# A change to a kernel

A Trainium2 kernel in raw Bass. Each change is traced through the code before it is run; then its result is given, and at the end why.

## The inputs

From the reference program:

~~~python
D_MODEL = 1024
BATCH = 1
SEQ = 512
DEPTH = 2
CTX_LEN = 256
GRID_W = 64
DIFF_HEADS = 4
DIFF_HEAD_DIM = 64
DIFF_WIDTH = DIFF_HEADS * 2 * DIFF_HEAD_DIM
POOL_WINDOWS = (2, 4, 8, 16)
POOL_GROUPS = 4
POOL_WIDTH = 512
POOL_GROUP_DIM = POOL_WIDTH // POOL_GROUPS
NAT_HEADS = 8
NAT_HEAD_DIM = 64
NAT_WIDTH = NAT_HEADS * NAT_HEAD_DIM
WIN_ROWS = 8
WIN_COLS = 16
N_BRANCHES = 3
IN_COLS = 3 * DIFF_WIDTH + POOL_WIDTH + 3 * NAT_WIDTH + N_BRANCHES * D_MODEL
D_FF = 4 * D_MODEL
Q_BLOCK = 128
ROPE_BASE = 10000.0
NORM_EPS = 1e-6
kernel_name = "hybrid_gated_diffattn_pool_natten_block"
_drawn_inputs = setup_inputs
def setup_inputs(seed: int = 0) -> dict:
    key = jax.random.key(seed)
    ks = jax.random.split(key, 24)
    def nrm(k, shape, std):
        return jax.random.normal(k, shape, jnp.float32) * std
    dh = DIFF_HEAD_DIM
    return {
        "x": nrm(ks[0], (BATCH, SEQ, D_MODEL), 1.0),
        "c": nrm(ks[1], (BATCH, D_MODEL), 1.0),
        "ctx": nrm(ks[2], (BATCH, CTX_LEN, D_MODEL), 1.0),
        "c_ctx": nrm(ks[3], (D_MODEL,), 1.0),
        "w_ada": nrm(ks[4], (DEPTH, D_MODEL, 6 * D_MODEL), 0.5 * D_MODEL ** -0.5),
        "b_ada": nrm(ks[5], (DEPTH, 6 * D_MODEL), 0.01),
        "g_mix": 1.0 + nrm(ks[6], (DEPTH, D_MODEL), 0.05),
        "g_mlp": 1.0 + nrm(ks[7], (DEPTH, D_MODEL), 0.05),
        "w_in": nrm(ks[8], (DEPTH, D_MODEL, IN_COLS), D_MODEL ** -0.5),
        "lambda_q1": nrm(ks[9], (DEPTH, dh), 0.1),
        "lambda_k1": nrm(ks[10], (DEPTH, dh), 0.1),
        "lambda_q2": nrm(ks[11], (DEPTH, dh), 0.1),
        "lambda_k2": nrm(ks[12], (DEPTH, dh), 0.1),
        "g_subln": 1.0 + nrm(ks[13], (DEPTH, 2 * dh), 0.05),
        "pool_w": nrm(ks[14], (DEPTH, POOL_GROUPS, POOL_GROUP_DIM, POOL_GROUP_DIM), POOL_GROUP_DIM ** -0.5),
        "pool_scale": 1.0 + nrm(ks[15], (DEPTH, POOL_WIDTH), 0.1),
        "nat_rpb": nrm(ks[16], (DEPTH, NAT_HEADS, 2 * WIN_ROWS - 1, 2 * WIN_COLS - 1), 0.1),
        "w_branch": nrm(ks[17], (DEPTH, N_BRANCHES, DIFF_WIDTH, D_MODEL), DIFF_WIDTH ** -0.5),
        "w_out": nrm(ks[18], (DEPTH, D_MODEL, D_MODEL), D_MODEL ** -0.5),
        "w_mlp1": nrm(ks[19], (DEPTH, D_MODEL, D_FF), D_MODEL ** -0.5),
        "w_mlp2": nrm(ks[20], (DEPTH, D_FF, D_MODEL), D_FF ** -0.5),
        "g_final": 1.0 + nrm(ks[21], (D_MODEL,), 0.05),
    }
def setup_inputs(seed=0):
    import zlib
    import numpy as np
    out = dict(_drawn_inputs(seed))
    spreads = {}
    factors = {'g_mix': 3.927,
     'lambda_q1': 8.0,
     'lambda_k1': 8.0,
     'lambda_q2': 8.0,
     'lambda_k2': 7.026,
     'g_subln': 6.471,
     'pool_scale': 2.786,
     'nat_rpb': 8.0}
    for name, (base, spread) in spreads.items():
        noise = np.random.default_rng([zlib.crc32(name.encode()), seed]).standard_normal(out[name].shape)
        drawn = base * np.exp(spread * noise) if base else spread * noise
        out[name] = __import__('jax').numpy.asarray(drawn.astype(out[name].dtype))
    for name, factor in factors.items():
        out[name] = (out[name] * factor).astype(out[name].dtype)
    return out
~~~

## The kernel

This version passes the check below. Parts that the changes do not touch are left out, as marked.

~~~python
import math
from contextlib import ExitStack
import concourse.bass as bass
from concourse import mybir
ALU = mybir.AluOpType
ACT = mybir.ActivationFunctionType
F32 = mybir.dt.float32
F32R = mybir.dt.float32r
AX_X = mybir.AxisListType.X
P = 128
DEPTH = 2
D = 1024
KC = D // P
SEQ, CTX = 512, 256
TOK = SEQ + CTX
# ... lines 16 to 23 left out
RING = 4
UNIT = 1024
ADA_UNITS = 6 * D // P
ADA_FIRST = 20
# ... lines 28 to 33 left out
        self.handle, self.known, self.count, self.seen = handle, known, 0, {}
    def made(self, key=None, by=1):
# ... lines 36 to 38 left out
    def after(self, key):
        return self.known.get(key, 1)
# ... lines 41 to 49 left out
class Plan:
    def __init__(self):
# ... lines 52 to 58 left out
        self.first, self.tile0, self.ada0, self.event0, self.kinds = {}, {}, {}, {}, {}
        self.tile_event, self.tile_unit, self.unit_event = [], [], []
        ada = event = 0
        for name, l, kinds in self.phases:
# ... lines 63 to 75 left out
def hybrid_block(nc, a, out, known):
    plan = Plan()
    FIRST, TILE, UNITS = plan.first, plan.tile0, plan.units
    with ExitStack() as ctx:
# ... lines 80 to 94 left out
        h_hi = at("h_hi", [KC, TOK], F32R, H0)
        h_lo = at("h_lo", [KC, TOK], F32R, H0 + KC * TOK * 4)
# ... lines 97 to 131 left out
        ada_rows = at("ada_rows", [2, P], F32, C0 - 8 * P)
        vec_rows = at("vec_rows", [2, P], F32, WK0 + 20 * TOK)
        hid = [(at(f"hid_hi{i}", [KC, TOK], F32R, o), at(f"hid_lo{i}", [KC, TOK], F32R, o + KC * TOK * 4),
                at(f"hid_f{i}", [KC, TOK], F32, o + KC * TOK * 4)) for i, o in enumerate((QK0, V0))]
        off = [C0]
        def const(name, shape, dt=F32):
            n = 1
# ... lines 139 to 145 stand in the diff
        mask = const("mask", [640])
        mods = const("mods", [DEPTH, 6, KC, 2])
        coef = const("coef", [DEPTH, 2, KC, 2])
        vecs = const("vecs", [66])
# ... lines 150 to 155 stand in the diff
        lam_e = const("lam_e", [DEPTH, 2])
        neg_lam = const("neg_lam", [DEPTH])
        g_sub = const("g_sub", [DEPTH])
        neg_max = const("neg_max", [4])
        total = const("total", [4])
        rtotal = const("rtotal", [4])
        assert off[0] <= nc.sbuf_usable_end, (off[0], nc.sbuf_usable_end)
        G_MIX, G_MLP, G_FIN, P_SC, G_SUB, COND = 0, 16, 32, 40, 48, 50
        ps = ctx.enter_context(nc.psum_tensor("ps", [P, 8, 512], F32))
        psf = ps[:, :, :].rearrange("p b n -> p (b n)")
        count = Counter(nc, ctx, known)
        consts_in = count("consts_in")
        x_in = count("x_in")
        vecs_in = count("vecs_in")
        lam_loaded = count("lam_loaded")
# ... lines 171 to 176 stand in the diff
        lam_exp = count("lam_exp")
        rope_in = count("rope_in")
        bias_in = count("bias_in")
        pw_in = count("pw_in")
        unit_in = [count(f"unit_in{i}") for i in range(RING)]
        hi_made = count("hi_made")
        lo_made = count("lo_made")
        tile_made = count("tile_made")
# ... lines 185 to 200 left out
        act_lo = count("act_lo")
# ... lines 202 to 223 left out
        for name, l, kinds in plan.phases:
# ... lines 225 to 228 left out
        def wait_tile(eng, tau):
            eng.wait_ge(tile_made.handle, plan.tile_event[tau])
        def wait_lo(eng, u, i=None):
            sem, v0 = (first_lo, u + 1) if u < ADA_FIRST else (lo_made, u + 1 - ADA_FIRST)
            eng.wait_ge(sem.handle, v0 if i is None else i * RING + v0)
# ... lines 234 to 241 left out
        def nat_items(l):
            items = []
            for c in range(WC):
                for g in range(4):
                    kind = 0 if g == 0 else 2 if g == 3 else 1
# ... lines 247 to 260 left out
        def _(sp):
            sp.dma_start(ident[:, :], a["c_ident"]).then_inc(consts_in.handle, 16)
# ... lines 263 to 272 left out
            for u in range(RING):
                sp.dma_start(raw[:, u, :].rearrange("p (k n) -> p k n", k=KC),
                             a["w_ada"][0].rearrange("(k p) n -> p k n", p=P)[:, :, P * u:P * u + P]).then_inc(unit_in[u].handle, 16)
# ... lines 276 to 282 left out
            def load(u, src, rows, i=None):
                wait_lo(sp, u - RING, i)
                dst = raw[:, u % RING, :].rearrange("p (k n) -> p k n", k=rows)
                sp.dma_start(dst, src).then_inc(unit_in[u % RING].handle, 16)
            def cols(w, j, n=P):
                return w.rearrange("(k p) n -> p k n", p=P)[:, :, bass.ts(j, n)]
            for name, l, kinds in plan.phases:
                u0, n = FIRST[name, l], len(kinds)
                w = None
                if name in ("in_a", "in_n", "in_p"):
                    c0 = {"in_a": IN_A, "in_n": IN_N, "in_p": IN_P}[name]
                    w = a["w_in"][l][:, c0:c0 + kinds.count("g") * P]
                elif name == "out":
                    w = a["w_out"][l]
                elif name.startswith("up"):
                    g = int(name[-1])
                    w = a["w_mlp1"][l][:, g * D:(g + 1) * D]
                elif name.startswith("down"):
                    g = int(name[-1])
                    w = a["w_mlp2"][l][g * D:(g + 1) * D, :]
                elif name == "ada":
                    pass
                else:
                    b = int(name[-1])
                    wg = a["w_in"][l][:, IN_G + b * D:IN_G + (b + 1) * D]
                    for half in range(2):
                        for j in range(4):
                            load(u0 + 6 * half + j, cols(wg, 4 * half + j), KC)
                        for j in range(2):
                            load(u0 + 6 * half + 4 + j, cols(a["w_branch"][l, b], 2 * half + j, 256), WC)
                    continue
                if name == "in_a" and l:
                    sp.wait_ge(tile_made.handle, plan.tile_event[TILE["down2", l - 1] + 7])
                    sp.dma_start(cos[:, :], a["c_cos"]).then_inc(rope_in.handle, 16)
                    sp.dma_start(sin[:, :], a["c_sin"]).then_inc(rope_in.handle, 16)
                ada_l, ada_c = divmod(plan.ada0[name, l], ADA_UNITS)
# ... lines 319 to 326 stand in the diff
                        load(u0 + j, source(j), KC)
                with sp.Fori(0, (n - f) // RING) as i:
                    for j in range(f, f + RING):
                        load(u0 + j, source(j, i), KC, i)
                if name == "in_n":
                    sp.wait_ge(biased.handle, biased.after(("clear", l)))
                    for cl in range(16):
                        k0, k1 = max(0, cl - 7), min(32, cl + 24)
                        src = bass.AP(a["nat_rpb"].tensor, a["nat_rpb"].offset + l * 8 * 15 * 31 + k0 + 7 - cl,
                                      [[8 * 31, 8], [31, 64], [1, k1 - k0]])
                        sp.dma_start(bias_raw[8 * cl:8 * cl + 8, :, :, k0:k1].rearrange("p r h c -> p (r h) c"), src).then_inc(bias_in.handle, 16)
                if name == "in_p":
# ... lines 339 to 346 left out
        def _(pool):
            with pool.Fori(0, (UNITS - ADA_FIRST) // RING) as i:
                for s in range(RING):
                    pool.wait_ge(hi_made.handle, i * RING + (ADA_FIRST + s + 1))
                    nc.gpsimd.tensor_tensor(w_lo[:, s, :], raw[:, s, :], w_hi[:, s, :], ALU.subtract).then_inc(lo_made.handle, 1)
        @block.scalar
        def _(act):
            def split_hi(u, tiles=None):
                if isinstance(u, int):
                    if u >= UNITS:
                        return
                    act.wait_ge(unit_in[u % RING].handle, 16 * (u // RING + 1))
                    if u >= RING:
                        act.wait_ge(tile_made.handle, plan.unit_event[u - RING])
                    s = u % RING
                nc.scalar.activation(w_hi[:, s, :], raw[:, s, :], ACT.Copy).then_inc(hi_made.handle, 1)
            def split_hi_loop(i, u, t):
                s = u % RING
                act.wait_ge(unit_in[s].handle, i * 16 + 16 * (u // RING + 1))
                act.wait_ge(tile_made.handle, i * RING + t)
                nc.scalar.activation(w_hi[:, s, :], raw[:, s, :], ACT.Copy).then_inc(hi_made.handle, 1)
            def take_ada(u, A, i=None):
                act.wait_ge(tile_made.handle, plan.unit_event[u] if i is None else i * RING + plan.unit_event[u])
                if A >= 2:
                    act.wait_ge(ada_turned.handle, A - 1 if i is None else i * 2 + (A - 1))
                nc.scalar.copy(ada_rows[0:4, A % 2, :], ps[0:4, 4 + A % 2, 0:P]).then_inc(ada_taken.handle, 1)
            def stream(name, l, body):
                kinds = plan.kinds[name, l]
                n, u0, t0, A0 = len(kinds), FIRST[name, l], plan.event0[name, l], plan.ada0[name, l]
# ... lines 376 to 401 left out
            def norm_act(l, which, n):
# ... lines 403 to 406 left out
                for c in range(KC):
                    act.wait_ge(affine.handle, affine.after((l, which, c)))
                    nc.scalar.activation(h_hi[:, c, 0:n], h_f[:, c, 0:n], ACT.Copy).then_inc(act_hi.handle, act_hi.made(("h", l, which, c)))
# ... lines 410 to 418 left out
            for l in range(DEPTH):
# ... lines 420 to 435 left out
                def turn_out_a(i):
# ... lines 437 to 442 left out
                    nc.scalar.copy(probsT_a[:, i // 2 % 2, 0:nb, e:e + P], ps[:, 4, 0:nb * P]).then_inc(turn_a.handle, turn_a.made(("a", l, i)))
                def take_oa(p):
                    h, q0, _ = items[2 * p]
                    act.wait_ge(pv_made.handle, pv_made.after(("pv", l, p)))
                    nc.scalar.copy(o_f[:, h, q0:q0 + 2 * P], ps[:, 6, 0:2 * P]).then_inc(o_out.handle, o_out.made(("a", l, p)))
# ... lines 448 to 472 left out
                def gates(name):
                    u0, t0 = FIRST[name, l], TILE[name, l]
# ... lines 475 to 499 left out
                def exp_n(s):
                    i, hh = subs[s]
                    c, q0, kind, k0, k1, tiles = nitems[i]
# ... lines 503 to 506 left out
                    nc.scalar.activation(probs_n[:, s % 3, 0:w], ps[:, s % 3, 0:w], ACT.Exp, bias=neg_max[:, s % 4:s % 4 + 1],
                                         accum_out=total[:, s % 4:s % 4 + 1]).then_inc(exp_made.handle, exp_made.made(("n", l, s)))
# ... lines 509 to 542 left out
                for g in range(4):
                    t0 = TILE[f"up{g}", l]
                    def relu(j):
                        wait_tile(act, t0 + j)
                        nc.scalar.activation(hid[g % 2][2][:, j, 0:n], tile_ps(t0 + j, n), ACT.Relu
                                             ).then_inc(tile_a.handle, tile_a.made(("tile", t0 + j)))
                    stream(f"up{g}", l, relu)
                    nxt = (DEPTH, 2, SEQ) if l == DEPTH - 1 else (l + 1, 0, TOK)
                    stream(f"down{g}", l, (lambda j: squares(*nxt, [j - 1] if j else [])) if g == 3 else None)
# ... lines 552 to 554 left out
        def _(pe):
            def product(tau, s, hi, lo, n, kc=KC, col=0, width=P, ready=None):
                for c in range(kc):
                    if ready:
                        ready(c)
                    wh = w_hi[:, s, c * width + col:c * width + col + P]
                    wl = w_lo[:, s, c * width + col:c * width + col + P]
                    for step, (w, act_) in enumerate(((wh, hi), (wh, lo), (wl, hi))):
                        for t0, t1 in segs(n):
                            m = pe.matmul(psf[:, 1024 * (tau % 2) + t0:1024 * (tau % 2) + t1], lhsT=w, rhs=act_[:, c, t0:t1],
                                          start=c == 0 and step == 0, stop=c == kc - 1 and step == 2)
                return m
            def tile(tau, *args, **kw):
                u = plan.tile_unit[tau]
                wait_taken(pe, tau)
                wait_lo(pe, u)
                product(tau, u % RING, *args, **kw).then_inc(tile_made.handle, 1)
            def ada(u, A, i=None):
                if A >= 2:
                    pe.wait_ge(ada_taken.handle, A - 1 if i is None else i * 2 + (A - 1))
                wait_lo(pe, u, i)
                s, bank = u % RING, 4 + A % 2
                for c in range(KC):
# ... lines 578 to 588 stand in the diff
                tok = n_tok if callable(n_tok) else lambda j: n_tok
                peel = RING if per == RING else 2 * RING
                turn = None
                for j in range(peel):
                    g, A = kinds[:j].count("g"), kinds[:j].count("a")
                    if kinds[j] == "a":
                        ada(u0 + j, A0 + A)
                        turn = A
# ... lines 597 to 605 stand in the diff
                v0 = tk.after(("tile", t0 + WC - 2))
                by = max(1, tk.after(("tile", t0 + WC - 1)) - v0)
                with pe.Fori(0, (n - peel) // RING) as i:
                    for j in range(peel, peel + RING):
                        g, A = kinds[:j].count("g"), kinds[:j].count("a")
                        if kinds[j] == "a":
                            ada(u0 + j, A0 + A, i)
                            turn = A
                        else:
                            pe.wait_ge(tk.handle, i * (per * by) + (v0 + (g - WC) * by))
# ... lines 616 to 622 stand in the diff
            pe.transpose(ps[:, 5, 192:192 + 96], vec_rows[0:96, 1, :], ident[0:96, 0:96]).then_inc(turned.handle, turned.made("vec1"))
            pe.wait_ge(setup.handle, setup.after("lam_pr"))
            pe.matmul(ps[:, 6, 0:2 * DEPTH], lhsT=ones[0:DH, :], rhs=lam_pr[0:DH, :, :].rearrange("p a b -> p (a b)"), start=True, stop=True
                      ).then_inc(turned.handle, turned.made("lam"))
            pe.wait_ge(setup.handle, setup.after("cond"))
# ... lines 628 to 634 stand in the diff
                        if c >= 2:
                            pe.wait_ge(turn_v.handle, turn_v.after(("x", c - 2)))
# ... lines 637 to 647 stand in the diff
            def h_ready(l, which):
                def ready(c):
                    pe.wait_ge(act_lo.handle, act_lo.after(("h", l, which, c)))
                return ready
            def values(l, tiles, key):
                for j, (t0, nk) in enumerate(tiles):
                    if j < 2:
                        last = taker[TILE[key, l] + 11]
                        pe.wait_ge(last.handle, last.after(("tile", TILE[key, l] + 11)))
                    else:
                        pe.wait_ge(turn_v.handle, turn_v.after((key, l, j - 2)))
                    for c in range(WC):
                        m = pe.transpose(ps[0:nk, 4 + j % 2, P * c:P * c + P], v_f[:, c, t0:t0 + nk], ident[:, :])
                    m.then_inc(turned.handle, turned.made((key, l, j)))
            for l in range(DEPTH):
                n = toks(l)
                mean_squares(l, 0, TOK)
                phase_loop("in_a", l, TOK if n == TOK else (lambda j: n if j < WC else TOK), h_hi, h_lo, h_ready(l, 0))
                values(l, V_TILES_A, "in_a")
# ... lines 667 to 677 left out
                def turn_pa(i):
# ... lines 679 to 685 left out
                    else:
                        pe.wait_ge(turn_v.handle, turn_v.after(("in_a", l, 5)))
                    for b in range(nb):
                        mm = pe.transpose(ps[:, 4 + b // 4, P * (b % 4):P * (b % 4) + P], probs_a[:, i % 2, 0, P * b:P * b + P], ident[:, :])
# ... lines 690 to 694 left out
                def weighted_a(p):
# ... lines 696 to 699 left out
                        pe.wait_ge(turn_v.handle, turn_v.after(("a", l, 2 * p + 1)))
# ... lines 701 to 707 stand in the diff
                    mm.then_inc(pv_made.handle, pv_made.made(("pv", l, p)))
# ... lines 709 to 726 left out
                def branch(name, hi, lo, ready):
                    t0 = TILE[name, l]
                    for half in range(2):
                        for j in range(4):
# ... lines 731 to 733 left out
                            tile(t0 + 8 * half + j, h_hi, h_lo, n)
                        for j in range(2):
                            for e in range(2):
                                tile(t0 + 8 * half + 4 + 2 * j + e, hi, lo, n, kc=WC, col=P * e, width=2 * P,
                                     ready=ready if half + j + e == 0 else None)
                branch("branch0", o_hi, o_lo, lambda c: pe.wait_ge(act_lo.handle, act_lo.after(("o", l, c))))
                phase_loop("in_n", l, TOK if n == TOK else (lambda j: n if j < WC else TOK), h_hi, h_lo, None)
                values(l, V_TILES_N, "in_n")
                nitems = nat_items(l)
                subs = [(i, hh) for i in range(len(nitems)) for hh in range(2)]
                def scores_n(s):
                    i, hh = subs[s]
                    c, q0, kind, k0, k1, tiles = nitems[i]
# ... lines 747 to 750 left out
                    if loc:
                        pe.matmul(ps[:, s % 3, 0:loc], lhsT=q[lo_:hi_, c, q0:q0 + P], rhs=k[lo_:hi_, c, k0:k1], start=True, stop=True)
                    pe.matmul(ps[:, s % 3, loc:loc + CTX], lhsT=q[lo_:hi_, c, q0:q0 + P], rhs=k[lo_:hi_, c, SEQ:TOK],
                              start=True, stop=True).then_inc(scores_made.handle, scores_made.made(("n", l, s)))
                def turn_pn(s):
# ... lines 756 to 760 left out
                    else:
                        pe.wait_ge(turn_v.handle, turn_v.after(("in_n", l, 6)))
                    for b, (j, off_, nk) in enumerate(tiles):
                        mm = pe.transpose(ps[0:nk, 4 + s % 2, P * b:P * b + P], probs_n[:, s % 3, off_:off_ + nk], ident[:, :])
                    mm.then_inc(turned.handle, turned.made(("n", l, s)))
                def weighted_n(s):
                    i, hh = subs[s]
                    c, q0, kind, k0, k1, tiles = nitems[i]
                    pe.wait_ge(turn_a.handle, turn_a.after(("n", l, s)))
# ... lines 770 to 776 stand in the diff
                                       rhs=probsT_n[0:nk, s % 2, b, :], start=b == 0, stop=b == len(tiles) - 1)
# ... lines 778 to 786 left out
                branch("branch2", o_hi, o_lo, lambda c: pe.wait_ge(act_lo.handle, act_lo.after(("on", l, per_c * c + per_c - 1))))
                phase_loop("in_p", l, n, h_hi, h_lo, None)
                pe.wait_ge(pw_in.handle, 16 * (l + 1))
                for g in range(WC):
                    pe.wait_ge(pooled_s.handle, pooled_s.after((l, g, "p")))
# ... lines 792 to 798 stand in the diff
                    mm.then_inc(pool_made.handle, pool_made.made((l, g)))
                branch("branch1", ob_hi, o_lo, lambda c: pe.wait_ge(act_lo.handle, act_lo.after(("ob", l, c))))
                phase_loop("out", l, n, m_hi, m_lo, lambda c: pe.wait_ge(act_lo.handle, act_lo.after(("m", l, c))))
# ... lines 802 to 813 stand in the diff
                    if i * 2 + e >= 2:
                        pi, pe_ = divmod(i * 2 + e - 2, 2)
                        pe.wait_ge(turn_v.handle, turn_v.after(("y", pi, pe_)))
                    for c in range(4 * e, 4 * e + 4):
                        pe.wait_ge(normed.handle, normed.after(("fin", c)))
                        mm = pe.transpose(ps[:, 4 + e, P * (c % 4):P * (c % 4) + P], x[:, c, P * i:P * i + P], ident[:, :])
                    mm.then_inc(turned.handle, turned.made(("y", i, e)))
        @block.vector
        def _(dve):
# ... lines 823 to 829 left out
            V.tensor_copy(vecs[:, :], ps[:, 5, 64:130]).then_inc(setup.handle, setup.made("vecs0"))
# ... lines 831 to 848 left out
                                ).then_inc(setup.handle, setup.made("lam"))
# ... lines 850 to 864 stand in the diff
                    V.tensor_copy(square_sum[0][:, :], square[0][:, 0, :]).then_inc(square_v.handle, square_v.made((0, 0, c)))
# ... lines 866 to 868 left out
                                    ).then_inc(square_v.handle, square_v.made((0, 0, c)))
# ... lines 870 to 877 stand in the diff
                V.tensor_tensor(dst, got[:, :, 0:2], dst, ALU.add).then_inc(collected.handle, collected.made())
# ... lines 879 to 884 stand in the diff
                    V.scalar_tensor_tensor(out=coef[:, l, w, :, s], in0=mods[:, l, 3 * w + 1, :, s], scalar=1.0,
# ... lines 886 to 890 left out
            collect("ada", 0)
# ... lines 892 to 900 left out
            def rsqrt_v(y, mean, t, key, scale=1.0):
                V.scalar_tensor_tensor(out=t, in0=mean, scalar=EPS / scale, in1=y, op0=ALU.add, op1=ALU.mult
                                       ).then_inc(rsq_v.handle, rsq_v.made((key[0] + "1", *key[1:])))
# ... lines 904 to 908 left out
            def norm_v(l, which, n):
# ... lines 910 to 916 left out
                def lo(c):
                    dve.wait_ge(act_hi.handle, act_hi.after(("h", l, which, c)))
                    V.tensor_tensor(h_lo[:, c, 0:n], h_f[:, c, 0:n], h_hi[:, c, 0:n], ALU.subtract
                                    ).then_inc(act_lo.handle, act_lo.made(("h", l, which, c)))
# ... lines 921 to 929 left out
            def plain(tau, dst, n, scale=None):
                wait_tile(dve, tau)
                if scale is None:
# ... lines 933 to 950 left out
            def values_v(l, tiles, key):
                for j, (t0, nk) in enumerate(tiles):
                    dve.wait_ge(turned.handle, turned.after((key, l, j)))
                    V.tensor_copy(v[0:nk, j, :], ps[0:nk, 4 + j % 2, :]).then_inc(turn_v.handle, turn_v.made((key, l, j)))
            for l in range(DEPTH):
                n = toks(l)
                norm_v(l, 0, TOK)
                t0 = TILE["in_a", l]
                dve.wait_ge(rope_in.handle, 32 * (l + 1))
                for j in range(12):
                    nt = n if j < WC else TOK
                    if j < 8:
# ... lines 963 to 968 stand in the diff
                items = diff_items(l)
                def max_a(i):
                    h, q0, (k0, k1) = items[i]
                    for m in range(2):
                        s = (2 * i + m) % 4
                        dve.wait_ge(scores_made.handle, scores_made.after(("a", l, i, m)))
                        V.tensor_reduce(neg_max[:, s:s + 1], psf[:, 1024 * m:1024 * m + k1 - k0], AX_X, ALU.max, negate=True
                                        ).then_inc(max_made.handle, max_made.made(("a", l, i, m)))
                def combine(i):
# ... lines 978 to 980 left out
                    V.reciprocal(rtotal[:, s:s + 2], total[:, s:s + 2]).then_inc(rsum.handle, rsum.made(("a", l, i)))
                    dve.wait_ge(rsum.handle, rsum.after(("a", l, i)))
                    V.tensor_scalar(rtotal[:, s + 1:s + 2], rtotal[:, s + 1:s + 2], neg_lam[:, l:l + 1], None, ALU.mult
                                    ).then_inc(rsum.handle, rsum.made())
                    V.tensor_scalar(probs_a[:, i % 2, 0, 0:w], probs_a[:, i % 2, 0, 0:w], rtotal[:, s:s + 1], None, ALU.mult
                                    ).then_inc(rsum.handle, rsum.made(("a0", l, i)))
                    dve.wait_ge(rsum.handle, rsum.after(("a0", l, i)))
                    V.scalar_tensor_tensor(out=probs_a[:, i % 2, 0, 0:w], in0=probs_a[:, i % 2, 1, 0:w], scalar=rtotal[:, s + 1:s + 2],
                                           in1=probs_a[:, i % 2, 0, 0:w], op0=ALU.mult, op1=ALU.add
                                           ).then_inc(probs_made.handle, probs_made.made(("a", l, i)))
                def turn_out_v(i):
                    h, q0, (k0, k1) = items[i]
                    if k0 == 0:
# ... lines 994 to 997 left out
                        V.tensor_copy(probsT_a[:, i // 2 % 2, 4:6, e:e + P], ps[:, 5, 0:2 * P].rearrange("p (b q) -> p b q", b=2)
# ... lines 999 to 1006 left out
                def lo_oa(h):
                    dve.wait_ge(act_hi.handle, act_hi.after(("oa", l, h)))
                    V.tensor_tensor(o_lo[:, h, 0:n], o_f[:, h, 0:n], o_hi[:, h, 0:n], ALU.subtract
                                    ).then_inc(act_lo.handle, act_lo.made(("o", l, h)))
# ... lines 1011 to 1029 left out
                def mix(name, b):
                    t0 = TILE[name, l]
                    def lo(c):
                        dve.wait_ge(act_hi.handle, act_hi.after(("m", l, c)))
                        V.tensor_tensor(m_lo[:, c, 0:n], m_f[:, c, 0:n], m_hi[:, c, 0:n], ALU.subtract
                                        ).then_inc(act_lo.handle, act_lo.made(("m", l, c)))
                    for c in range(KC):
# ... lines 1037 to 1048 left out
                        if b == 1 and c:
                            lo(c - 1)
                    if b == 1:
                        lo(KC - 1)
                mix("branch0", 0)
                t0 = TILE["in_n", l]
                dve.wait_ge(tile_v.handle, tile_v.after(("tile", TILE["branch0", l] + 15)))
                V.memset(bias_raw[:, :, :, :], 0.0).then_inc(biased.handle, biased.made(("clear", l)))
                for j in range(12):
# ... lines 1058 to 1063 stand in the diff
                nitems = nat_items(l)
                subs = [(i, hh) for i in range(len(nitems)) for hh in range(2)]
# ... lines 1066 to 1075 left out
                def max_n(s):
                    i, hh = subs[s]
                    c, q0, kind, k0, k1, tiles = nitems[i]
                    loc = k1 - k0
                    dve.wait_ge(scores_made.handle, scores_made.after(("n", l, s)))
                    if loc:
                        if s % (len(subs) // WC) == 0:
                            dve.wait_ge(biased.handle, biased.after(("bm", l, c)))
                        V.tensor_tensor(ps[:, s % 3, 0:loc], ps[:, s % 3, 0:loc], bias[:, hh, MASKO[kind]:MASKO[kind] + loc], ALU.add
                                        ).then_inc(biased.handle, biased.made(("s", l, s)))
                        dve.wait_ge(biased.handle, biased.after(("s", l, s)))
                    V.tensor_reduce(neg_max[:, s % 4:s % 4 + 1], ps[:, s % 3, 0:loc + CTX], AX_X, ALU.max, negate=True
                                    ).then_inc(max_made.handle, max_made.made(("n", l, s)))
                def divide_n(s):
                    i, hh = subs[s]
                    c, q0, kind, k0, k1, tiles = nitems[i]
                    w = k1 - k0 + CTX
                    dve.wait_ge(exp_made.handle, exp_made.after(("n", l, s)))
                    V.reciprocal(rtotal[:, s % 4:s % 4 + 1], total[:, s % 4:s % 4 + 1]).then_inc(rsum.handle, rsum.made(("n", l, s)))
                    dve.wait_ge(rsum.handle, rsum.after(("n", l, s)))
                    V.tensor_scalar(probs_n[:, s % 3, 0:w], probs_n[:, s % 3, 0:w], rtotal[:, s % 4:s % 4 + 1], None, ALU.mult
                                    ).then_inc(probs_made.handle, probs_made.made(("n", l, s)))
                def o_lo_n(i):
                    c, q0 = nitems[i][:2]
                    dve.wait_ge(act_hi.handle, act_hi.after(("on", l, i)))
                    V.tensor_tensor(o_lo[:, c, q0:q0 + P], ps[:, o_bank(i), 0:P], o_hi[:, c, q0:q0 + P], ALU.subtract
                                    ).then_inc(act_lo.handle, act_lo.made(("on", l, i)))
# ... lines 1103 to 1113 left out
                t0 = TILE["in_p", l]
# ... lines 1115 to 1119 left out
                for g in range(WC):
# ... lines 1121 to 1123 left out
                        V.tensor_copy(u_pad[:, g, SEQ + 3 * UPAD:SEQ + 3 * UPAD + CTX], tile_ps(tau, TOK, SEQ)
                                      ).then_inc(pooled_s.handle, pooled_s.made())
# ... lines 1126 to 1131 stand in the diff
                    w = 2 << g
                    src = u_pad[:, g, :]
# ... lines 1134 to 1170 left out
                if l == 0:
                    collect("in_p", 0)
                    half_gate(0)
                    coefficients(0, 1)
                for g in range(WC):
                    b = 2048 + 1024 * (g % 2)
                    dve.wait_ge(act_hi.handle, act_hi.after(("ob", l, g)))
                    V.scalar_tensor_tensor(out=o_lo[:, g, 0:n], in0=psf[:, b:b + n], scalar=vecs[:, P_SC + WC * l + g:P_SC + WC * l + g + 1],
                                           in1=ob_hi[:, g, 0:n], op0=ALU.mult, op1=ALU.subtract
                                           ).then_inc(act_lo.handle, act_lo.made(("ob", l, g)))
                mix("branch1", 1)
                def residual(name, six, norm=None):
                    t0 = TILE[name, l]
                    for c in range(KC):
                        if norm and c:
                            square_add(*norm[:2], c - 1, norm[2])
                        wait_tile(dve, t0 + c)
                        for s, (a0, a1) in enumerate(segs(n)):
# ... lines 1189 to 1194 stand in the diff
                for g in range(4):
                    hh_, hl_, hf_ = hid[g % 2]
                    for c in range(KC):
                        dve.wait_ge(tile_a.handle, tile_a.after(("tile", TILE[f"up{g}", l] + c)))
                        V.tensor_tensor(hf_[:, c, 0:n], hf_[:, c, 0:n], hf_[:, c, 0:n], ALU.mult).then_inc(hid_s.handle, hid_s.made(("sq", l, g, c)))
                        dve.wait_ge(hid_s.handle, hid_s.after(("sq", l, g, c)))
                        V.tensor_copy(hh_[:, c, 0:n], hf_[:, c, 0:n]).then_inc(hid_s.handle, hid_s.made(("hi", l, g, c)))
# ... lines 1202 to 1207 stand in the diff
                    residual(f"down{g}", 5, norm)
                    if norm:
                        square_add(*norm[:2], KC - 1, norm[2])
                    dve.wait_ge(tile_v.handle, tile_v.after(("tile", TILE[f"down{g}", l] + 7)))
                    if l == 0 and g < 2:
                        collect(f"down{g}", 0)
# ... lines 1214 to 1218 left out
            for i in range(4):
                for e in range(2):
                    dve.wait_ge(turned.handle, turned.after(("y", i, e)))
                    V.tensor_copy(x_rows[:, i, 512 * e:512 * e + 512], ps[:, 4 + e, :]).then_inc(turn_v.handle, turn_v.made(("y", i, e)))
        return count.counted()
_FLAT = ("b_ada", "g_mix", "g_mlp", "g_final", "pool_scale", "g_subln", "c", "c_ctx")
_INS = ("x", "c", "ctx", "c_ctx", "w_ada", "b_ada", "g_mix", "g_mlp", "w_in", "lambda_q1", "lambda_k1", "lambda_q2", "lambda_k2",
# ... lines 1226 to 1237 left out
    for kind, g, o, c0 in ((0, 0, MASKO[0], 0), (1, 1, MASKO[1], 8), (2, 3, MASKO[2], 40)):
# ... lines 1239 to 1273 left out
~~~

## The check

Each version is built for the chip and then run in the instruction-level simulator with its race detector on. The run must end, and the outputs must be finite and agree with the reference within bounds. A version can fail by a data race, a semaphore race, a deadlock, NaN or inf, wrong values, a read of memory that it has not written, or a refusal by the build. The simulator fills memory that was never written with NaN and refuses most reads of bytes that still belong to an earlier tile.

## Change 1, to the kernel above

~~~diff
--- before.py
+++ after.py
@@ -139,7 +139,7 @@
             for s in shape:
                 n *= s
             t = at(name, shape, dt, off[0])
-            off[0] += (n * 4 + 31) // 32 * 32
+            off[0] += (n * 4 + 15) // 16 * 16
             return t
         ident = const("ident", [P])
         ones = const("ones", [P])
@@ -150,6 +150,7 @@
         edge = const("edge", [4, 2, 8])
         cond_hl = const("cond_hl", [KC, 4], F32R)
         cond_t = const("cond_t", [KC, 2])
+        ada_cols = const("ada_cols", [ADA_FIRST, 4])
         eps = const("eps", [1])
         lam_in = const("lam_in", [DEPTH, 4])
         lam_pr = const("lam_pr", [DEPTH, 2])
@@ -171,6 +172,7 @@
         setup = count("setup")
         ada_taken = count("ada_taken")
         ada_turned = count("ada_turned")
+        ada_out = count("ada_out")
         collected = count("collected")
         first_lo = count("first_lo")
         silu_t = count("silu_t")
@@ -319,8 +321,10 @@
                 per = {"a": kinds[:RING].count("a"), "g": kinds[:RING].count("g")}
                 def source(j, i=None):
                     kind = kinds[j]
-                    c = kinds[:j].count(kind) + (ada_c if kind == "a" else 0)
-                    return cols(a["w_ada"][ada_l] if kind == "a" else w, c if i is None else i * per[kind] + c)
+                    c = kinds[:j].count(kind)
+                    if kind == "a":
+                        return cols(a["w_ada"][ada_l], ada_c + c if i is None else i * per[kind] + (ada_c + c))
+                    return w.rearrange("(k p) n -> p k n", p=P)[:, :, bass.ds(P * c if i is None else i * (per[kind] * P) + P * c, P)]
                 f = RING if u0 < ADA_FIRST + RING else 0
                 if u0 == ADA_FIRST:
                     for j in range(f):
@@ -578,11 +582,12 @@
                     pe.matmul(ps[0:4, bank, 0:P], lhsT=cond_hl[:, c, :], rhs=w_hi[:, s, P * c:P * c + P], start=c == 0, stop=False)
                     m = pe.matmul(ps[0:2, bank, 0:P], lhsT=cond_hl[:, c, 0:2], rhs=w_lo[:, s, P * c:P * c + P], start=False, stop=c == KC - 1)
                 m.then_inc(tile_made.handle, 1)
-            def turn_ada(A, j, i=None):
+            def turn_ada(A, i=None):
                 pe.wait_ge(ada_taken.handle, A + 1 if i is None else i * 2 + (A + 1))
-                o = ps[:, 6, 4 * j:4 * j + 4] if i is None else ps[:, 6, bass.ds(i * 8 + 4 * j, 4)]
-                pe.transpose(o, ada_rows[0:4, A % 2, :], ident[0:4, 0:4]).then_inc(ada_turned.handle, 1)
-            def phase_loop(name, l, n_tok, hi, lo, ready, before_turn=None):
+                if A >= 2:
+                    pe.wait_ge(ada_out.handle, A - 1 if i is None else i * 2 + (A - 1))
+                pe.transpose(ps[:, 6 + A % 2, 0:4], ada_rows[0:4, A % 2, :], ident[0:4, 0:4]).then_inc(ada_turned.handle, 1)
+            def phase_loop(name, l, n_tok, hi, lo, ready):
                 kinds = plan.kinds[name, l]
                 n, u0, t0, A0 = len(kinds), FIRST[name, l], TILE[name, l], plan.ada0[name, l]
                 per, a_per = kinds[:RING].count("g"), kinds[:RING].count("a")
@@ -597,9 +602,7 @@
                     else:
                         tile(t0 + g, hi, lo, tok(g), ready=ready if g == 0 else None)
                         if turn is not None:
-                            if turn == 0 and before_turn:
-                                before_turn()
-                            turn_ada(A0 + turn, turn)
+                            turn_ada(A0 + turn)
                 if n <= peel:
                     return
                 tk = taker[t0 + WC - 2]
@@ -616,7 +619,7 @@
                             wait_lo(pe, u0 + j, i)
                             product(t0 + g, (u0 + j) % RING, hi, lo, tok(g)).then_inc(tile_made.handle, 1)
                             if turn is not None:
-                                turn_ada(A0 + turn, turn, i)
+                                turn_ada(A0 + turn, i)
             pe.wait_ge(vecs_in.handle, 16 * 8)
             pe.wait_ge(consts_in.handle, 48)
             pe.transpose(ps[:, 5, 64:64 + 66], vec_rows[0:66, 0, :], ident[0:66, 0:66]).then_inc(turned.handle, turned.made("vec0"))
@@ -628,7 +631,7 @@
             for A in range(ADA_FIRST):
                 ada(A, A)
                 if A:
-                    turn_ada(A - 1, A - 1)
+                    turn_ada(A - 1)
                 if A == 7:
                     pe.wait_ge(x_in.handle, 16 * (4 * ROWS + 2))
                     for c in range(KC):
@@ -637,11 +640,11 @@
                         for i in range(6):
                             m = pe.transpose(psf[:, 1024 * (c % 2) + P * i:1024 * (c % 2) + P * i + P], x_rows[:, i, P * c:P * c + P], ident[:, :])
                         m.then_inc(turned.handle, turned.made(("x", c)))
-            turn_ada(ADA_FIRST - 1, ADA_FIRST - 1)
+            turn_ada(ADA_FIRST - 1)
             def mean_squares(l, which, n):
                 pe.wait_ge(square_v.handle, square_v.after((l, which, KC - 1)))
                 if l == 0 and which == 0:
-                    pe.wait_ge(collected.handle, collected.after(("ada", 0)))
+                    pe.wait_ge(ada_out.handle, ADA_FIRST)
                 for t0, t1 in segs(n):
                     m = pe.matmul(psf[:, 3072 + t0:3072 + t1], lhsT=ones[:, :], rhs=square_sum[which % 2][:, t0:t1], start=True, stop=True)
                 m.then_inc(stat_made.handle, stat_made.made(("sq", l, which)))
@@ -701,7 +704,7 @@
                     if p:
                         pe.wait_ge(o_out.handle, o_out.after(("a", l, p - 1)))
                     elif l == 0:
-                        pe.wait_ge(collected.handle, collected.after(("in_a", 0)))
+                        pe.wait_ge(ada_out.handle, plan.ada0["in_a", 0] + plan.kinds["in_a", 0].count("a"))
                     for b in range(nb):
                         mm = pe.matmul(ps[:, 6, 0:2 * P], lhsT=v[:, k0 // P + b, P * h:P * h + P], rhs=probsT_a[:, p % 2, b, :],
                                        start=b == 0, stop=b == nb - 1)
@@ -770,7 +773,7 @@
                     if i >= 2 and hh == 0:
                         pe.wait_ge(act_lo.handle, act_lo.after(("on", l, i - 2)))
                     if s == 0 and l == 0:
-                        pe.wait_ge(collected.handle, collected.after(("in_n", 0)))
+                        pe.wait_ge(ada_out.handle, plan.ada0["in_n", 0] + plan.kinds["in_n", 0].count("a"))
                     h = 2 * c + hh
                     for b, (j, off_, nk) in enumerate(tiles):
                         mm = pe.matmul(ps[DH * hh:DH * hh + DH, o_bank(i), 0:P], lhsT=v[0:nk, j, DH * h:DH * h + DH],
@@ -792,7 +795,7 @@
                     if g >= 2:
                         pe.wait_ge(act_lo.handle, act_lo.after(("ob", l, g - 2)))
                     if g == 1 and l == 0:
-                        pe.wait_ge(collected.handle, collected.after(("in_p", 0)))
+                        pe.wait_ge(ada_out.handle, plan.ada0["in_p", 0] + plan.kinds["in_p", 0].count("a"))
                     b = 2048 + 1024 * (g % 2)
                     for t0, t1 in segs(n):
                         mm = pe.matmul(psf[:, b + t0:b + t1], lhsT=pool_w[:, g, :], rhs=pooled[:, g, t0:t1], start=True, stop=True)
@@ -802,12 +805,8 @@
                 mean_squares(l, 1, n)
                 for g in range(4):
                     hh_, hl_, _ = hid[g % 2]
-                    def free(key):
-                        return (lambda: pe.wait_ge(collected.handle, collected.after(key))) if l == 0 and key else None
-                    before = [None, ("down0", 0), ("down1", 0), ("up2", 0)][g]
-                    phase_loop(f"up{g}", l, n, h_hi, h_lo, h_ready(l, 1) if g == 0 else None, free(before))
-                    phase_loop(f"down{g}", l, n, hh_, hl_, lambda c: pe.wait_ge(act_lo.handle, act_lo.after(("hid", l, g, c))),
-                               free((f"up{g}", 0)))
+                    phase_loop(f"up{g}", l, n, h_hi, h_lo, h_ready(l, 1) if g == 0 else None)
+                    phase_loop(f"down{g}", l, n, hh_, hl_, lambda c: pe.wait_ge(act_lo.handle, act_lo.after(("hid", l, g, c))))
             mean_squares(DEPTH, 2, SEQ)
             for i in range(4):
                 for e in range(2):
@@ -850,15 +849,22 @@
             def lo_first(u):
                 dve.wait_ge(hi_made.handle, u + 1)
                 V.tensor_tensor(w_lo[:, u % RING, :], raw[:, u % RING, :], w_hi[:, u % RING, :], ALU.subtract).then_inc(first_lo.handle, 1)
+            def take_ada(A, j):
+                dve.wait_ge(ada_turned.handle, A + 1)
+                V.tensor_copy(ada_cols[:, j, :], ps[:, 6 + A % 2, 0:4]).then_inc(ada_out.handle, 1)
             for s in range(2):
                 V.tensor_copy(mods[:, :, :, :, s].rearrange("p l i k -> p (l i k)"), ps[:, 5, 192:288]).then_inc(setup.handle, setup.made("b"))
             for u in range(8):
                 lo_first(u)
+                if u >= 3:
+                    take_ada(u - 3, u - 3)
             for c in range(KC):
                 dve.wait_ge(turned.handle, turned.after(("x", c)))
                 V.tensor_copy(x[:, c, :], psf[:, 1024 * (c % 2):1024 * (c % 2) + TOK]).then_inc(turn_v.handle, turn_v.made(("x", c)))
-            for u in range(8, ADA_FIRST):
-                lo_first(u)
+            for u in range(8, ADA_FIRST + 3):
+                if u < ADA_FIRST:
+                    lo_first(u)
+                take_ada(u - 3, u - 3)
             for c in range(KC):
                 dve.wait_ge(squared.handle, squared.after(("sq", 0, 0, c)))
                 if c == 0:
@@ -870,8 +876,8 @@
             mf = mods[:, :, :, :, :].rearrange("p l i k s -> p (l i k) s")
             def collect(name, l):
                 A0, n = plan.ada0[name, l], plan.kinds[name, l].count("a")
-                dve.wait_ge(ada_turned.handle, A0 + n)
-                got = ps[:, 6, 0:4 * n].rearrange("p (k s) -> p k s", s=4)
+                dve.wait_ge(ada_out.handle, A0 + n)
+                got = ada_cols[:, 0:n, :]
                 dst = mf[:, A0:A0 + n, :]
                 if A0 == 0:
                     dve.wait_ge(setup.handle, setup.after("b"))
@@ -879,6 +885,9 @@
                 dve.wait_ge(collected.handle, collected.count)
                 V.tensor_tensor(dst, got[:, :, 2:4], dst, ALU.add).then_inc(collected.handle, collected.made((name, l)))
                 dve.wait_ge(collected.handle, collected.count)
+            def take_ada_of(name, l, j):
+                if "a" in plan.kinds[name, l]:
+                    take_ada(plan.ada0[name, l] + j, j)
             def coefficients(l, w):
                 g0 = (G_MIX if w == 0 else G_MLP) + KC * l
                 for s in range(2):
@@ -963,6 +972,7 @@
                         rope(t0 + j, (q if j < 4 else k)[:, j % 4, :], nt, SCALE if j < 4 else 1.0, j)
                     else:
                         plain(t0 + j, v_f[:, j - 8, 0:nt], nt)
+                    take_ada_of("in_a", l, j)
                 values_v(l, V_TILES_A, "in_a")
                 if l == 0:
                     collect("in_a", 0)
@@ -1058,6 +1068,7 @@
                     nt = n if j < WC else TOK
                     dst = (q, k, v_f)[j // 4]
                     plain(t0 + j, dst[:, j % 4, 0:nt], nt, SCALE if j < 4 else None)
+                    take_ada_of("in_n", l, j)
                 values_v(l, V_TILES_N, "in_n")
                 if l == 0:
                     collect("in_n", 0)
@@ -1126,6 +1137,7 @@
                     V.tensor_copy(u_pad[:, g, UPAD:UPAD + SEQ].rearrange("p (r c) -> p c r", r=ROWS),
                                   tile_ps(tau, SEQ).rearrange("p (c r) -> p c r", r=ROWS)
                                   ).then_inc(tile_v.handle, tile_v.made(("tile", tau)))
+                    take_ada_of("in_p", l, g)
                     dve.wait_ge(tile_v.handle, tile_v.after(("tile", tau)))
                     if n > SEQ or g == 0:
                         dve.wait_ge(pooled_s.handle, pooled_s.after(("zero", l)) + (g + 1 if n > SEQ and False else 0))
@@ -1189,6 +1201,7 @@
                             V.scalar_tensor_tensor(out=x[:, c, a0:a1], in0=tile_ps(t0 + c, a1, a0), scalar=mods[:, l, six, c, s:s + 1],
                                                    in1=x[:, c, a0:a1], op0=ALU.mult, op1=ALU.add
                                                    ).then_inc(tile_v.handle, tile_v.made(("tile", t0 + c)))
+                        take_ada_of(name, l, c)
                 residual("out", 2, (l, 1, n))
                 square_add(l, 1, KC - 1, n)
                 norm_v(l, 1, n)
@@ -1202,6 +1215,7 @@
                         dve.wait_ge(hid_s.handle, hid_s.after(("hi", l, g, c)))
                         V.tensor_tensor(hl_[:, c, 0:n], hf_[:, c, 0:n], hh_[:, c, 0:n], ALU.subtract
                                         ).then_inc(act_lo.handle, act_lo.made(("hid", l, g, c)))
+                        take_ada_of(f"up{g}", l, c)
                     if l == 0:
                         collect(f"up{g}", 0)
                     norm = None if g < 3 else (l + 1, 0, TOK) if l + 1 < DEPTH else (DEPTH, 2, SEQ)
~~~

### Trace

1. Hunks in order.
 - `const`: rounding goes from 32 to 16 bytes, so the offsets of later constants move.
 - New `ada_cols` [20, 4] F32 in SBUF, and new semaphore `ada_out`.
 - `source`: the column slice is rewritten with `bass.ds` for the "g" units.
 - `turn_ada`: destination becomes `ps[:, 6 + A % 2, 0:4]`, with a new wait on `ada_out`.
 - `phase_loop`: loses `before_turn`.
 - `mean_squares`, `weighted_a`, `weighted_n` and the pool product wait on `ada_out` instead of `collected`.
 - DVE: `take_ada` copies PSUM to `ada_cols`. It is interleaved with `lo_first` at the start, and with tiles of in_a, in_n, in_p, residuals and up. `collect` reads `ada_cols`.

2. Space and alignment. The constants before: ident 512, ones 512, mask 2560, mods 768, coef 256, vecs 288, edge 256, cond_hl 128, cond_t 64, eps 32, lam_in 32, lam_pr 32, lam_e, neg_lam, g_sub, neg_max, total and rtotal 32 each (192). Sum 5632. After: vecs 272, eps 16, lam_pr 16, the last six 16 each (96), plus ada_cols 320. Sum 5808, a growth of 176 bytes. `C0` and the usable end are not printed, so `assert off[0] <= nc.sbuf_usable_end` cannot be evaluated. Starts at multiples of 16 satisfy the element-size rule for F32 that the Trainium skill gives for operand starts. What `at` demands is left out. This stays a residual risk without a printed fault.

3. `source`. Old slice: `ts(i*per+c, 128)`, starting at 128·(i·per+c). New: `i * (per[kind] * P) + P * c`, the same number. With per 2, i=1, c=4, both give 768. The ada arm is the same sum regrouped. At the calls of `source`, `w` is None only for phase "ada", whose kinds never reach the "g" arm. Closed.

4. How many "a" units per phase? Two layers of 48 give 96; 20 come first, leaving 76. Old collects name in_a, in_n, in_p, up0..3, down0 and down1: 12+12+4+32+16 = 76, one per tile. `turn_ada` follows each "g", and the loop multiplies by 2 per ring, so the order is a g a g. Each trip advances A by 2, so the bank A%2 in the rolled loop stays fixed across i, and DVE's `6 + A % 2` agrees; each A0 (20, 32, 44, 48, 56, ...) is even. The largest collection is 20, which `ada_cols` holds; DVE's j stays at 0 to 11 in the phases.

5. Slot reuse between PE and DVE. Turn A waits `ada_out >= A - 1`, meaning takes 0..A-2 are complete, exactly the previous user of that bank. `take_ada` waits `ada_turned >= A + 1`. A=0 and 1: no wait, first use. Middle: in_a loop trip i=1, j=9, turn=4: A=24, wait ada_out ≥ 2+23 = 25, for actual index 26, correct. Last in_a turn: i=3, turn=5, actual 31, wait 6+24 = 30, correct. PE writes one bank while DVE reads the other, so there is no collision. Each transpose of [4,128] writes all 128 partitions of the four columns read.

6. First phase: does DVE's take stall its own `lo_first`? At u=3 DVE makes lo 3, then wants turned ≥ 1. PE makes turn 0 after ada(1), which needs lo 1 only. In general take(u-3) needs turn(u-3), which needs ada(u-2), hence lo u-2, already issued, and ada_out ≥ u-4, i.e. take u-5, earlier. At A=7, turn 6 needs ada_out ≥ 5: take 4, done at u=7, before DVE enters the x copies. PE then transposes x. Next, ada(8) needs lo 8, DVE's first act after the copies; turn 7 needs ada_out ≥ 6, i.e. take 5, at u=8. At the end, u=20, 21, 22 take 17, 18, 19; turn 19 needs ada_out ≥ 18, take 17, whose turn preceded. No cycle. The ACT ordering in this part is left out. On the printed lines ACT's `take_ada(A)` needs only tile_made and turn A-2, and split_hi(u) needs tile u-4, so nothing closes a cycle through DVE.

7. Lambda product in `ps[:, 6, 0:2 * DEPTH]` against turn 0. The old turn 0 also wrote `ps[:, 6, 0:4]` at the same program point, so that ordering rests on the same waits (the lo waits and the one on `ada_taken` among them). Bank 7 is new here, and no printed setup instruction uses it.

8. Deadlock in the phases. For tile j in in_a, PE's tile j already requires tile j-2 taken by DVE. Turn j adds take j-2, which DVE does directly after tile j-2's last instruction and which needs turn j-2, already issued by PE. in_n is the same after `mix("branch0", 0)`. In up, take j-2 follows DVE's square, hi and lo steps, which need `tile_a` of tile j-2; tile j on PE required that relu too. ACT's next `take_ada` waits for turn A-2, and PE's turn A does not wait on any ACT instruction behind it apart from its own take, as before. Phase borders: the first turn of up1 waits ada_out ≥ A0-1, take 6 of down0, which DVE reaches without up1. In in_p, `take_ada_of("in_p", l, g)` stands right after the tile copy; turn 3 waits take 1, and all prior turns exist. Closed.

9. Other users of banks 6 and 7.
 - `mean_squares(0,0)` writes psf 3072 onward (banks 6 and 7) after `ada_out >= 20`.
 - in_a's first turn follows tile 0, whose `ready` waits for `act_lo` of h, made from the finished statistics of both segments.
 - `weighted_a` writes bank 6 after ada_out ≥ 32, all in_a takes.
 - in_n's turns come after branch0, whose ready waits for every ("o", l, c), behind the bank-6 copies.
 - `weighted_n` waits for 44. in_p's turns follow branch2, gated on `act_lo` ("on") of the last item of each c, so both o banks have been read, whichever `o_bank` gives.
 - The pool product at g=1 (3072, banks 6 and 7) waits for 48; g=0 uses banks 4 and 5.
 - branch1 waits for ("ob", c), so the up0 turns are clear of it, and also of `mean_squares(0,1)` through `h_ready(l, 1)`.
 - Removed `free(...)` waits: the old bank layout needed whole-phase collection, while the per-A wait of step 5 replaces it.

10. `mean_squares(1,0)` has no `ada_out` wait. Does it overwrite bank 6/7 while up3's last take reads? The DVE stream executes `collect("up3", 0)`, whose first line is `dve.wait_ge(ada_out.handle, A0 + n)`. The later square_v increments come behind that wait, and PE waits for square_v of KC-1. Ordered through a semaphore, not through queue order alone.

11. `ada_cols` on DVE. The skill warns that a same-engine read after write needs a semaphore; `collect` waits ada_out = A0+n, all takes so far, before reading. Overwrite by the next phase's takes: `collect` ends with `dve.wait_ge(collected.handle, collected.count)` after both adds. `got` [128, n, 2] from SBUF with `dst` in SBUF starts on the same quadrant and is legal. `ada_out` has one incrementing engine, so no wait can be met by different engines. For layer 1 no kinds contain "a", so no take is issued.

12. Weighing. The riskiest new access is the transpose into `ps[:, 6 + A % 2, 0:4]`, closed by `pe.wait_ge(ada_out.handle, ...)` with A-1, and by the `ada_out` wait in `collect` for layer 1's statistics. The remaining doubt is the unprinted SBUF limit and allocator alignment. The forecast is a pass.

Verdict before the run: it passes the check (chance of passing: 86 in 100).

### Result

The version was refused by the build.

~~~text
AssertionError: SBUF tensor edge_107 offset=228304 not aligned to 32
  line 1282, in build: return nc, hybrid_block(nc, a, out, known)
  line 150, in hybrid_block: edge = const("edge", [4, 2, 8])
  line 141, in const: t = at(name, shape, dt, off[0])
  line 93, in at: return nc.alloc_sbuf_tensor_at(name, [P] + shape, dt, offset=off)
~~~

## Trying a fix

`at` refuses `edge_107` at 228304, which is not a multiple of 32: 228304 = 32 · 7134 + 16. `const` advances `off[0]` by the rounded size. From `ident` to `coef` the sizes are 512, 512, 2560, 768 and 256, all multiples of 32. `vecs` has 66 words, 264 bytes, and `off[0] += (n * 4 + 15) // 16 * 16` advances it by only 272, so `edge` starts 16 bytes off. That changed line set it off. Step 2 left the allocator's demand open. The repair must round every size to 32, because `eps`, `lam_pr` and the six small constants after it take 16 bytes each under the same line and can misplace the next start. Moving `edge` alone would leave those.

~~~diff
--- before.py
+++ after.py
@@ -140,5 +140,5 @@
                 n *= s
             t = at(name, shape, dt, off[0])
-            off[0] += (n * 4 + 15) // 16 * 16
+            off[0] += (n * 4 + 31) // 32 * 32
             return t
         ident = const("ident", [P])
~~~

The message gives `C0` = 228304 - 4880 = 223424, a multiple of 32, so every constant now starts aligned. The constants total 5632 + 320 = 5952 bytes and end at 229376, exactly the 224 KiB of a partition. The assertion permits equality, but fails if `nc.sbuf_usable_end` is lower; the old end was 229056. That limit, and a race in the untested `ada_out` handshake, are the remaining risks. A pass is expected. Chance of passing: 86 in 100.

The patched version was refused by the build.

~~~text
AssertionError: (229376, 229368)
  line 1283, in kernel: _, counted = build({})
  line 1282, in build: return nc, hybrid_block(nc, a, out, known)
  line 163, in hybrid_block: assert off[0] <= nc.sbuf_usable_end, (off[0], nc.sbuf_usable_end)
~~~

### A second try, on top of the first

The first fault is gone: every start passes the alignment test, but the first patch fell short on space. The message gives `off[0]` as 229376 and `nc.sbuf_usable_end` as 229368. From 223424, the old constants took 5632 bytes and ended at 229056, leaving 312; `ada_cols` adds 20 · 4 · 4 = 320, so the end is 8 bytes too high. The line that adds `ada_cols` set it off, and it needs all 20 rows because the opening loops fill them before `collect("ada", 0)`. A repair must free 8 bytes with 32-byte starts kept. `total` and `rtotal` hold 16 bytes each but take 32 each. One eight-word constant holds both, with two disjoint views, and leaves the assertion as it is.

~~~diff
--- before.py
+++ after.py
@@ -159,6 +159,7 @@
         g_sub = const("g_sub", [DEPTH])
         neg_max = const("neg_max", [4])
-        total = const("total", [4])
-        rtotal = const("rtotal", [4])
+        totals = const("totals", [8])
+        total = totals[:, 0:4]
+        rtotal = totals[:, 4:8]
         assert off[0] <= nc.sbuf_usable_end, (off[0], nc.sbuf_usable_end)
         G_MIX, G_MLP, G_FIN, P_SC, G_SUB, COND = 0, 16, 32, 40, 48, 50
~~~

The constants now take 5920 bytes and end at 229344, below 229368, with every start a multiple of 32. The views cover words 0 to 3 and 4 to 7, so no bytes are newly shared. Their printed users slice them, as `psf`, also a view, is sliced. A left-out use that needs a tensor handle is a small risk; the larger one is a race or deadlock in the `ada_out` handshake, which has not yet run. A pass remains likely. Chance of passing: 85 in 100.

The patched version passed the check.

The simulator run confirms the constants' layout with both patches, and that the `ada_out` handshake completes with no race, deadlock or wrong value; no chip ran it. Together the two patches cure both faults for the check. They give up only the 16-byte rounding; `ada_cols` and its copies stay. The first try said that the repair must round every size to 32. That is too strict: only the starts have to be multiples of 32, and leaving the last constant, `rtotal`, unpadded would have ended the total at 229360, below the limit; that form was not run. The second patch on its own, without the restored rounding, was never run.

## Why change 1 failed

The deciding rule is the builder's, shown by its first refusal: a tensor placed by hand through `nc.alloc_sbuf_tensor_at`, called as here with only an `offset`, must start at a multiple of 32 bytes, even where its elements are 4-byte F32 values. Before the change, `const` rounded every size up to 32, so an aligned `C0` kept all later starts aligned.

The second fault has a rule of its own: the kernel's assertion counts each constant with its padding, so the rounded total from `C0` must not exceed 229368 - 223424 = 5944 bytes. The old constants used 5632 of them. With 32-byte rounding and `ada_cols` they need 5952, and with `total` and `rtotal` in one constant 5920.

On a chip. The build refuses this version, so no program exists and nothing reaches a chip.

The trace in hindsight. Step 2 went wrong. It worked out that `vecs` shrinks to 272 bytes, but never carried that into the next start. It then wrote that starts "at multiples of 16 satisfy the element-size rule". That rule from the Trainium skill concerns an operand's start for its dtype. A tensor's placement is judged by the builder's own rule, and the step left what `at` demands open without working out a single start.

The change edits the one line that kept every start at one remainder modulo 32. Since 272 is not a multiple of 32, `vecs` and `edge` cannot both start on a 32-byte boundary, whatever `C0` is. The question was left as a residual risk, and step 12 still forecast a pass.

The byte totals 5632 and 5808 in step 2 recount correctly, and 5808 would have met the limit that the second message gives. The doubt about space became a fault only once the rounding was restored. The in_a counts in step 5 (waits of 25 and 30 for A = 26 and 31) also hold on the printed lines. The first two builds stopped before any of the synchronisation was simulated; the patched version ran it and passed.

To carry over. When a change alters the rounding in a hand-written SBUF allocator, compute the start of each following tensor modulo the old rounding and treat that rounding as a possible placement rule of the builder. An element-size alignment rule for operands does not show that the placement is accepted. When the rounding is restored, add up the space again with every new tensor in it.
